# A change to a kernel

A Trainium2 kernel in Tile. Each change is traced through the code before it is run; then its result is given, and at the end why.

## The inputs

From the reference program:

~~~python
D_MODEL = 1024
BATCH = 1
SEQ = 512
DEPTH = 2
GRID_W = 64
ROPE_THETA = 10000.0
EPS = 1e-6
Q_BLOCK = 128
MLA_HEADS = 8
MLA_Q_LORA = 256
MLA_KV_LORA = 128
MLA_NOPE = 64
MLA_ROPE = 32
MLA_V = 64
MLA_QK = MLA_NOPE + MLA_ROPE
GQA_HEADS = 8
GQA_KV_HEADS = 2
GQA_HEAD_DIM = 64
POOL_WINDOWS = (2, 4, 8, 16)
POOL_GROUPS = 4
POOL_GROUP = 128
POOL_WIDTH = POOL_GROUPS * POOL_GROUP
N_BRANCH = 3
MLA_OUT = MLA_HEADS * MLA_V
GQA_OUT = GQA_HEADS * GQA_HEAD_DIM
D_FF = 2816
CONV_W = 3
IN_SIZES = (MLA_Q_LORA, MLA_KV_LORA, MLA_ROPE,
            GQA_HEADS * GQA_HEAD_DIM, GQA_KV_HEADS * GQA_HEAD_DIM, GQA_KV_HEADS * GQA_HEAD_DIM,
            POOL_WIDTH, N_BRANCH * D_MODEL)
IN_WIDTH = (MLA_Q_LORA + MLA_KV_LORA + MLA_ROPE
            + (GQA_HEADS + 2 * GQA_KV_HEADS) * GQA_HEAD_DIM
            + POOL_WIDTH + N_BRANCH * D_MODEL)
kernel_name = 'hybrid_mla_gqa_pool_convffn_encoder'
_drawn_inputs = setup_inputs
def setup_inputs(seed: int = 0) -> dict:
    key = jax.random.key(seed)
    ks = jax.random.split(key, 24)
    f32 = jnp.float32
    def dense(k, shape, fan_in):
        return jax.random.normal(k, shape, f32) * (fan_in ** -0.5)
    def gain(k, shape):
        return 1.0 + 0.1 * jax.random.normal(k, shape, f32)
    L = DEPTH
    conv_center = jnp.zeros((CONV_W, 1), f32).at[CONV_W // 2].set(1.0)
    return {
        'x': jax.random.normal(ks[0], (BATCH, SEQ, D_MODEL), f32),
        'attn_norm_g': gain(ks[1], (L, D_MODEL)),
        'w_in': dense(ks[2], (L, D_MODEL, IN_WIDTH), D_MODEL),
        'mla_q_norm_g': gain(ks[3], (L, MLA_Q_LORA)),
        'mla_w_uq': dense(ks[4], (L, MLA_Q_LORA, MLA_HEADS * MLA_QK), MLA_Q_LORA),
        'mla_kv_norm_g': gain(ks[5], (L, MLA_KV_LORA)),
        'mla_w_ukv': dense(ks[6], (L, MLA_KV_LORA, MLA_HEADS * (MLA_NOPE + MLA_V)), MLA_KV_LORA),
        'mla_q_head_g': gain(ks[7], (L, MLA_QK)),
        'mla_k_head_g': gain(ks[8], (L, MLA_QK)),
        'gqa_q_head_g': gain(ks[9], (L, GQA_HEAD_DIM)),
        'gqa_k_head_g': gain(ks[10], (L, GQA_HEAD_DIM)),
        'pool_w': dense(ks[11], (L, POOL_GROUPS, POOL_GROUP, POOL_GROUP), POOL_GROUP),
        'pool_scale': gain(ks[12], (L, POOL_WIDTH)),
        'w_branch_mla': dense(ks[13], (L, MLA_OUT, D_MODEL), MLA_OUT),
        'w_branch_gqa': dense(ks[14], (L, GQA_OUT, D_MODEL), GQA_OUT),
        'w_branch_pool': dense(ks[15], (L, POOL_WIDTH, D_MODEL), POOL_WIDTH),
        'w_out': dense(ks[16], (L, D_MODEL, D_MODEL), D_MODEL),
        'ffn_norm_g': gain(ks[17], (L, D_MODEL)),
        'ffn_w_up': dense(ks[18], (L, D_MODEL, 2 * D_FF), D_MODEL),
        'ffn_conv_w': conv_center[None] + 0.3 * jax.random.normal(ks[19], (L, CONV_W, 2 * D_FF), f32),
        'ffn_conv_b': 0.01 * jax.random.normal(ks[20], (L, 2 * D_FF), f32),
        'ffn_w_down': dense(ks[21], (L, D_FF, D_MODEL), D_FF),
    }
def setup_inputs(seed=0):
    import zlib
    import numpy as np
    out = dict(_drawn_inputs(seed))
    spreads = {}
    factors = {'mla_q_norm_g': 7.654,
     'mla_kv_norm_g': 4.207,
     'mla_q_head_g': 6.963,
     'mla_k_head_g': 6.554,
     'gqa_q_head_g': 8.0,
     'gqa_k_head_g': 8.0,
     'ffn_conv_b': 5.543}
    for name, (base, spread) in spreads.items():
        noise = np.random.default_rng([zlib.crc32(name.encode()), seed]).standard_normal(out[name].shape)
        drawn = base * np.exp(spread * noise) if base else spread * noise
        out[name] = __import__('jax').numpy.asarray(drawn.astype(out[name].dtype))
    for name, factor in factors.items():
        out[name] = (out[name] * factor).astype(out[name].dtype)
    return out
~~~

## The kernel

This version passes the check below. Parts that the changes do not touch are left out, as marked.

~~~python
import heapq
from contextlib import ExitStack
import numpy as np
import concourse.bass as bass
import concourse.tile as tile
from concourse import mybir
from concourse._compat import with_exitstack
F32 = mybir.dt.float32
F32R = mybir.dt.float32r
I32 = mybir.dt.int32
AF = mybir.ActivationFunctionType
ALU = mybir.AluOpType
AX = mybir.AxisListType
PSUM = bass.MemoryType.PSUM
P = 128
T = 512
D = 1024
KC = D // P
L = 2
EPS = 1e-6
GRID_W = 64
D_FF = 2816
FC = D_FF // P
WINDOWS = (2, 4, 8, 16)
SLOT = 512
NSLOT = 47
WIDE = 528
NWIDE = 5
RAW = 3
ALONE = 8
EXTRA = (("q", 2, (2, 5)), ("n", 2, (6, 7)), ("v", 1, (1, 3)))
SOONER = {1: 4 * KC, 0: 7 * KC}
SPARE = KC
LAG = {2: 1, 1: 4, 0: 8}
PRO = 0.47
MID = 5
PRE_A = 16
PRE_B = 8
LA, LAP, LAF = 3, 4, 6
SIZES = (2, 5, 5, 5, 5)
PLACE = ((0, 1), (2, 3, 4, 5), (0, 1), (2, 3, 4, 5), (0, 1))
KEEP = 3
FORMS = ("11", "12", "1", "22", "2", "4", "3")
SPOTS = ("22", "2", "4")
SKIP = (0, 3, 3, 3, 3)
FETCH = (30, 26, 22, 18)
NEXT = 8
EARLY = {0: (0,), 1: (1, 2), 2: (3,), 3: (4,), 4: (5,), 5: (6,)}
END = object()
RSQRT_BITS = 1597463007.0
SLACK = 35
PLAN = {"gqa": (-4.2, -1.0, -0.2, -0.3, 0.65, 2.411, 4.57, 32.003),
        "mla": (-6.2, -2.9, -1.0, -0.4, 0.64, 1.678, 1.82, 35.5)}
D_ROW, D_OUT, D_IN, D_LAT = 3.4, 3.2, 4.0, 9.0
D_SUM, D_FIRST = 2.0, (2.4, 2.4, 2.0, 2.4)
D_ISSUE, D_ADD = 0.9, 4.5
REST = 0.4
W_BIAS = 2.54
C_BIAS = 0.2
PRM_AG, PRM_FG, PRM_PS, PRM_CQ, PRM_CKV = 0, 8, 16, 20, 22
PRM_W0 = 23
PRM_W1 = PRM_W0 + 2 * FC
PRM_W2 = PRM_W1 + 2 * FC
PRM_B = PRM_W2 + 2 * FC
PRM_MQ = PRM_B + 2 * FC
NPRM = PRM_MQ + 2
C_ID, C_CG, C_SG, C_CM, C_SM, C_EDGE, C_GRP, C_SEL = 0, 128, 384, 640, 768, 896, 960, 1088
NCST = C_SEL + 16
def _order(br):
    r, lag = [], LAG[br]
    for m in range(KC + lag):
        r += [(k, pos.index(m)) for k, b, pos in EXTRA if b == br and m in pos]
        if m < KC:
            r.append(("g", m))
        if m >= lag:
            r.append(("b", m - lag))
    return r
WIDTHS = {"g": [T, T], "b": [T], "q": [384, 384], "n": [256], "v": [256]}
UNITS = {"g": KC, "b": 4, "q": 4, "n": 2, "v": 2}
def _widths():
    r = [384] * KC + [T] * 8 + [T] * KC + [288] * MID + [T] + [288] * (KC - MID)
    r = [("u" if KC + 3 <= n < KC + 6 else "p", wd) for n, wd in enumerate(r)]
    for br in (2, 1, 0):
        late = []
        for k, m in _order(br):
            added = k in "gb" and br == 0 or br == 1 and (k == "v" or k == "g" and 1 <= m <= 3)
            ws = [("u" if added else "p", wd) for wd in WIDTHS[k]]
            if k in "nv":
                late = ws
            else:
                r += ws[:1] + late + ws[1:]
                late = []
    return r + [("v", T)] * 6 + [("u", T)] * (2 * KC - 6)
def _groups():
    e = np.cumsum(SIZES)
    return [(int(b - n), int(b)) for n, b in zip(SIZES, e)]
def _dealt():
    starts = [len(SPOTS) * (c0 - SIZES[0]) + n for (c0, _), n in zip(_groups(), SKIP)]
    at = [0] * (len(SPOTS) * (FC - SIZES[0]))
    for g in range(1, len(SIZES)):
        a, n = starts[g], starts[g + 1 if g + 1 < len(SIZES) else g] - starts[g]
        units = KC * SIZES[g - 1]
        if not n:
            n = len(at) - a
            units -= KEEP * SIZES[g - 1]
        for s in range(n):
            at[a + s] = units * (s + 1) // n - units * s // n
    return at
def _ffn():
    toks, late, dealt = [], [], iter(_dealt())
    for g, (c0, c1) in enumerate(_groups()):
        for n, c in enumerate(range(c0, c1)):
            if g == 0:
                toks += [("u", c, 0), ("u", c, 1)]
                continue
            for f in FORMS:
                toks.append(("f", c, f))
                if f in SPOTS:
                    k = next(dealt)
                    toks += late[:k]
                    late = late[k:]
        late += [("d", g, m, i) for m in range(KC) for i in range(c1 - c0)]
    return toks + late
def _layer_units():
    r = _widths()
    for n in FETCH:
        r.insert(len(r) - n, ("next",))
    for tok in _ffn():
# ... lines 129 to 168 left out
        self.gen, self.total, self.done = gen, total, 0
# ... lines 170 to 182 left out
class Clock:
    SEM = 0.15
    def __init__(self):
        self.now, self.n, self.heap, self.busy = 0.0, 0, [], False
        self.fin, self.free, self.ready = 0.0, {}, {}
        self.source = self.last = None
    def at(self, dt, fn):
        heapq.heappush(self.heap, (self.now + dt, self.n, fn))
        self.n += 1
    def took(self, engine, cost):
        start = self.now + (0.0 if self.source is None else 0.13 if self.source == engine else self.SEM)
        self.free[engine] = max(start, self.free.get(engine, 0.0)) + cost
        self.last = engine
        self.fin = max(self.fin, self.free[engine])
    def pop(self):
        t, _, fn = heapq.heappop(self.heap)
        keep, self.now = self.now, t
        busy, self.busy = self.busy, True
        self.fin = t
        fn()
        self.busy = busy
        self.now = keep
    def to(self, t):
        if self.busy:
            return
        while self.heap and self.heap[0][0] <= max(t, self.now):
            self.pop()
        self.now = max(t, self.now)
    def done(self, *key):
        self.ready[key] = self.fin + self.SEM
# ... lines 213 to 217 left out
    def has(self, *keys):
        return all(self.ready.get(k, 1e9) <= self.now for k in keys)
    def chain(self, *steps, after=0.2):
        def go(n, source=None):
            if n == len(steps):
                return
            keys, fn = steps[n] if isinstance(steps[n], tuple) else ((), steps[n])
            late = [self.ready.get(k, self.now + 0.5) for k in keys]
            if late and max(late) > self.now:
                self.at(max(late) - self.now, lambda: go(n))
                return
            self.fin, self.source, self.last = self.now, source, None
            fn()
            source, self.source = self.last, None
            self.at(max(0.0, self.fin - self.now), lambda: go(n + 1, source))
        self.at(after, lambda: go(0))
# ... lines 234 to 239 left out
        self.ck, self.eng, self.kind, self.table = ck, eng, kind, 0
# ... lines 241 to 279 left out
def trunk(ctx: ExitStack, tc: tile.TileContext, x, w, prm, gb, cst, out):
    nc = tc.nc
    ctx.enter_context(tc.manual_schedule())
    ck = Clock()
    at, need, done, chain = ck.at, ck.need, ck.done, ck.chain
    V, A, G = Engine(ck, nc.vector, "DVE"), Engine(ck, nc.scalar, "ACT"), Engine(ck, nc.gpsimd, "Pool")
    PE, SY = nc.tensor, nc.sync
# ... lines 287 to 316 left out
    def soonest(*tags):
# ... lines 318 to 320 left out
        return min(tags, key=lambda t: banks[t][0])
    def free(tag):
        heapq.heappush(banks[tag], ck.fin + ck.SEM)
    def f(ap):
        return ap.bitcast(F32)
# ... lines 326 to 332 left out
    def w_dma():
        i = st["dma"]
        t = rawp.tile([P, 1024], F32, tag="raw", name=f"raw{i}") if kinds[i] == 0 else slot("raw")
        SY.dma_start(t[:, :swidth[i]], w[int(soff[i]):int(soff[i + 1])].rearrange("(p c) -> p c", p=P))
# ... lines 337 to 345 left out
    def w_free(i):
# ... lines 347 to 352 left out
        at(ck.fin - ck.now, go)
# ... lines 354 to 357 left out
    def by_transfer(hi, lo, r):
        A.activation(hi, r, AF.Copy)
        A.activation(lo, f(hi), AF.Copy, scale=-1.0)
        ck.free["Pool"] = max(ck.free.get("Pool", 0.0), ck.fin + ck.SEM)
        ck.took("Pool", D_ISSUE)
        nc.gpsimd.dma_start(f(lo), r, accum_op=ALU.add)
        ck.fin += D_ADD
    def w_split():
# ... lines 366 to 377 left out
        ck.fin = ck.now
        if kind == "u":
            by_transfer(hi[:, :wd], lo[:, :wd], r)
        else:
# ... lines 382 to 385 left out
            e = V if j < KC + 3 or kind == "v" else G if wd == 256 else pick(W_BIAS, ck.fin + ck.SEM)
            ck.free[e.kind] = max(ck.free.get(e.kind, 0.0), ck.fin + ck.SEM)
# ... lines 388 to 396 left out
    def w_form(j, form, pi, own=False):
# ... lines 398 to 400 left out
        ck.fin = ck.now
# ... lines 402 to 429 left out
    def pick(bias, t=0.0):
        t = max(t, ck.now)
# ... lines 432 to 444 left out
    def mm(o, lhsT, rhs, start, stop, again=False):
        PE.matmul(o, lhsT=lhsT, rhs=rhs, start=start, stop=stop, skip_group_check=again)
        n = rhs.shape[-1]
        ck.to(ck.now + (n / 2400.0 + 0.0133 if st["ffn"] else max(0.107, n / 2370.0)))
    def turn(o, src):
        PE.transpose(o, src, ident)
        ck.to(ck.now + 0.107)
    def mm3(o, lh, ll, rh, rl, start, stop, again=False):
        mm(o, lh, rh, start, False, again)
        mm(o, lh, rl, False, False, again)
        mm(o, ll, rh, False, stop, again)
# ... lines 456 to 469 left out
        steps = []
# ... lines 471 to 493 left out
    def rsqrt_steps(a, n, key, eng=None):
        if n == 8:
            return [lambda: G.tensor_tensor(a, a, bc(mhalf, [P, 8]), ALU.pow), lambda: done(*key)]
# ... lines 497 to 505 left out
        return [guess, *[lambda to=to: newton(to) for to in (y, y, a)], lambda: done(*key)]
# ... lines 507 to 512 left out
    def norm_finish(gen, out, force=False):
        if gen not in parts or not (force or ck.ready.get(("prt", gen), 1e9) + D_FIRST[gen] <= ck.now):
# ... lines 515 to 517 left out
        mm(s2[:, :16], C[:, C_GRP:C_GRP + P], parts.pop(gen), True, True)
# ... lines 519 to 531 left out
    def copy(out, in_, psum=True, bias=C_BIAS):
# ... lines 533 to 535 left out
        act = max(ck.now, ck.free.get("ACT", 0.0)) + 0.09 + 0.00084 * n
        dve = max(ck.now, ck.free.get("DVE", 0.0)) + 0.07 + (0.00105 if psum else 0.00053) * n
# ... lines 538 to 564 left out
    def layer(l, sq, xsrc):
# ... lines 566 to 571 left out
        at(0.5 if l else 8.0, lambda: SY.dma_start(gt[:, :512], gb[l].partition_broadcast(P)))
# ... lines 573 to 596 left out
        def tok_major(banks, wd, between=None):
            for kc in range(KC):
# ... lines 599 to 602 left out
                if st["use"] <= 2:
                    order = ((HH, wh), (HH, wl), (HL, wh)) if kc == 0 else ((HH, wh), (HL, wh), (HH, wl))
                    for n, (x_, w_) in enumerate(order):
                        for b in range(4):
                            mm(banks[b][:, :wd], x_[:, kc, b * P:b * P + P], w_[:, :wd], kc + n == 0, False)
# ... lines 608 to 653 left out
        def pool_steps(g, acc, tag):
# ... lines 655 to 673 left out
            def mix():
# ... lines 675 to 683 left out
                chain(*tail, after=ck.fin - ck.now)
# ... lines 685 to 697 left out
        def lat_turn():
# ... lines 699 to 703 left out
            def put(b):
                SY.dma_start(d[b], trs[b][:, :384])
                ck.fin = ck.now + (D_OUT if b == 3 else 0.1)
            def get(j):
                to = slot("tf")
                src = d.rearrange("b (i f) (c t) -> c f (b i) t", i=4, t=32)
                for c in range(4):
                    SY.dma_start(to[32 * c:32 * c + 32, :T].rearrange("f (g t) -> f g t", t=32), src[4 * j + c])
                chain(*split(lat[j][0][:, :T], lat[j][1][:, :T], to[:, :T], col(PRM_CQ + j)),
                      lambda: done("latT", l, j), after=D_LAT)
                ck.fin = ck.now + 1.5
# ... lines 715 to 721 left out
        VG, KAB = [], []
# ... lines 723 to 726 left out
        for j in range(2):
            KAB.append((slot("ka", F32R), slot("kb", F32R)))
# ... lines 729 to 736 left out
        def gq_square(b):
# ... lines 738 to 743 left out
            chain(sums, after=ck.fin - ck.now + 0.1)
        def gq_rope(b):
# ... lines 746 to 751 left out
            chain(add, lambda: done("gqr", l, b), after=ck.fin - ck.now)
# ... lines 753 to 782 left out
        def gk_evac():
            for b in range(4):
                A.activation(gkn[:, b * P:b * P + P], kvb[b][:, 0:P], AF.Copy, scale=rtok(b))
            chain(*rope_steps(heads(gk1), heads(gkn), *(
                bc(tabs[1][:, o:o + 256].rearrange("p (b f) -> p b f", b=4)[:, :, None, :], [P, 4, 2, 64])
                for o in (0, 256)), [P, 4, 2, 64], 32, V), lambda: done("gkr", l), after=ck.fin - ck.now)
# ... lines 789 to 799 left out
        def kv_evac(b):
# ... lines 801 to 810 left out
            chain(lo, after=ck.fin - ck.now + 0.1)
        chain(gk_evac, gk_square, gk_sum, *rsqrt_steps(ssr[:, 32:40], 8, ("ssk", l)), ([("gkr", l)], gk_norm))
        chain(*[lambda b=b: kv_evac(b) for b in range(4)], after=2.0)
        def gk_turn():
# ... lines 815 to 817 left out
            def hi():
                for j in range(2):
                    ka, kb = KAB[j]
                    js = slice(64 * j, 64 * j + 64)
                    A.activation(ka[0:64, :T], kT[js], AF.Copy)
                    A.activation(ka[64:128, :T], f(ka[0:64, :T]), AF.Copy)
            def lo():
                for j in range(2):
                    ka, kb = KAB[j]
                    js = slice(64 * j, 64 * j + 64)
                    V.tensor_tensor(kb[0:64, :T], kT[js], f(ka[0:64, :T]), ALU.subtract)
# ... lines 829 to 832 left out
        def gates(br, okey, odst, mode):
# ... lines 834 to 843 left out
            def branch(m):
# ... lines 845 to 860 left out
                def fin():
                    SY.dma_start(XM[:, m, :], xsrc[m])
# ... lines 863 to 867 left out
                else:
                    mh, ml = slot("mgh", F32R), slot("mgl", F32R)
                    merged[m] = (mh, ml)
                    chain(product, add, *split(mh[:, :T], ml[:, :T], XM[:, m, :]), fin)
# ... lines 872 to 1021 left out
        def block_turn(what, h, srcs, n):
# ... lines 1023 to 1029 left out
            def put():
                SY.dma_start(d, tr[:, :P * n])
                ck.fin = ck.now + D_OUT
            def get():
                for j in range(n):
                    SY.dma_start(to[32 * j:32 * j + 32, :T].rearrange("f (i c) -> f i c", i=4),
                                 d.rearrange("(i f) (j c) -> j f i c", i=4, j=n)[j])
                ck.fin = ck.now + D_IN
                if n == 3:
                    G.memset(to[96:128, :T], 1.0 if what == "tk" else 0.0)
                done(what, l, h)
            return turn_blocks, put, get
        def mla_turn(what, h):
            m = (MQ if what == "tq" else MK)[h // 4]
            chain(([("mq" if what == "tq" else "mk", l, h // 4)], lambda: None),
                  *block_turn(what, h, [(0, 4, m[:, :, h % 4, :])], 3), after=0.0)
        def attention(kind, fill, okey, odst):
            gqa = kind == "gqa"
            hs, ot = {}, []
            def key(*k):
                return (kind, l) + k
            def t_q(h):
                if gqa:
                    return t_pair(h) if h % 2 == 0 else None
                s = hs.setdefault(h, {})
                need(("tq", l, h))
                qf = turned.pop(("tq", h))
                qa, qb = s["qa"], s["qb"] = slot("qa", F32R), slot("qb", F32R)
                def lo():
                    G.tensor_tensor(qb[:, :T], qf[:, :T], f(qa[:, :T]), ALU.subtract)
                    done(*key("q", h))
                chain(lambda: A.activation(qf[:, :T], qf[:, :T], AF.Copy, scale=gcol),
                      lambda: A.activation(qa[:, :T], qf[:, :T], AF.Copy), lo, after=0.0)
            def t_pair(h):
                if h:
                    need(("tp", l, h))
                    tp = turned.pop(("tp", h))[:, :T]
                else:
                    tp = ps("mi")
                    for b in range(4):
                        need(("gqn", l, b))
                        turn(tp[:, b * P:b * P + P], gqo[b][:, :P])
                need(("kab", l))
                steps = []
                for i in range(2):
                    s = hs[h + i] = {}
                    s["ka"], s["kb"] = KAB[h // 4]
                    qa, qb = s["qa"], s["qb"] = slot("qa", F32R), slot("qb", F32R)
                    own, other = slice(64 * i, 64 * i + 64), slice(64 - 64 * i, P - 64 * i)
                    def hi(qa=qa, qb=qb, own=own):
                        V.memset(f(qb[64:128, :T]), 0.0)
                        A.activation(qa[own, :T], tp[own], AF.Copy)
                    def lo(i=i, qa=qa, qb=qb, own=own, other=other):
                        (G if h else V).tensor_tensor(qa[other, :T], tp[own], f(qa[own, :T]), ALU.subtract)
                        if i == 1 and h == 0:
                            free("mi")
                        A.activation(qb[0:64, :T], qa[own, :T], AF.Copy)
                        done(*key("q", h + i))
                    steps.append((hi, lo))
                chain(steps[0][0], steps[1][0], steps[0][1], steps[1][1])
            def go_turn(h):
                if not gqa:
                    mla_turn("tq", h)
                    mla_turn("tk", h)
                elif h in (2, 4, 6):
                    chain(([("gqn", l, b) for b in range(4)], lambda: None),
                          *block_turn("tp", h, [(b, 1, gqo[b][:, None, 64 * h:64 * h + P]) for b in range(4)], 4),
                          after=0.0)
            def t_k(h):
                if gqa:
                    return
                s = hs.setdefault(h, {})
                need(("tk", l, h))
                kf = turned.pop(("tk", h))
                ka, kb = s["ka"], s["kb"] = slot("kh", F32R), slot("kl", F32R)
                def hi():
                    A.activation(ka[:, :T], kf[:, :T], AF.Copy)
                    done(*key("kh", h))
                def lo():
                    G.tensor_tensor(kb[:, :T], kf[:, :T], f(ka[:, :T]), ALU.subtract)
                    done(*key("kl", h))
                chain(hi, lo, after=0.0)
            def s_max(h, b):
                s = hs[h]
                need(key("q", h))
                if not gqa:
                    need(key("kh", h))
# ... lines 1117 to 1128 stand in the diff
            def probs(h, k):
                s = hs[h]
                need(key("m", h), key("q", h))
                if not gqa:
                    need(key("kl", h))
                tag = soonest("ST", "mi")
                sc = ps(tag)
                kb_ = slice(k * P, k * P + P)
                if gqa:
                    mm(sc, s["ka"][:, kb_], s["qa"][:, :T], True, False)
                    mm(sc, s["kb"][:, kb_], s["qb"][:, :T], False, True)
                else:
                    mm(sc, s["kb"][:, kb_], s["qa"][:, :T], True, False)
                    mm(sc, s["ka"][:, kb_], s["qb"][:, :T], False, False)
                    mm(sc, s["ka"][:, kb_], s["qa"][:, :T], False, True)
                ph, pl = slot("ph", F32R), slot("pl", F32R)
                s["p", k] = (ph, pl)
                def ex():
                    A.activation(sc, sc, AF.Exp)
                def hi():
                    copy(ph[:, :T], sc)
                    done(*key("ph", h, k))
                def lo():
                    V.tensor_tensor(pl[:, :T], sc, f(ph[:, :T]), ALU.subtract)
                    done(*key("pl", h, k))
                def rest():
                    if k == 0:
                        s["t"] = slot("vt", F32R)
                        A.activation(s["t"][:, :T], sc, AF.Copy, scale=vals(h, k)[1])
                    else:
                        t = s["t"][:, :T]
                        V.scalar_tensor_tensor(t, sc, vals(h, k)[1], f(t),
                                               ALU.mult, ALU.add)
                    free(tag)
                    if k == 3:
                        done(*key("t", h))
                chain(ex, hi, lo, ([("vg", l, k) if gqa else ("vm", l, k, h // 4)], rest))
            def vals(h, k):
                if gqa:
                    need(("vg", l, k))
                    vh, v0 = VG[k]
                    return vh[:, h // 4, :], v0[:, h // 4:h // 4 + 1]
                need(("vm", l, k, h // 4))
                vh, v0 = VM[k, h // 4]
                return vh[:, h % 4, :], v0[:, h % 4:h % 4 + 1]
            def av_hi(h, k):
                s = hs[h]
                need(key("ph", h, k))
                if k == 0:
                    s["av"] = ps("AV")
                mm(s["av"], vals(h, k)[0], s["p", k][0][:, :T], k == 0, False)
            def av_lo(h, k):
                s = hs[h]
                need(key("pl", h, k))
                mm(s["av"], vals(h, k)[0], s.pop(("p", k))[1][:, :T], False, False)
            def av_rest(h):
                s = hs[h]
                need(key("t", h))
                mm(s["av"], unit, s["t"][:, :T], False, True)
                o_out(h)
            def o_out(h):
                s = hs.pop(h)
                if h % 2 == 0:
                    ot[:] = [slot("oraw"), slot("osum")]
                raw, sums = ot
                js = slice(64 * (h % 2), 64 * (h % 2) + 64)
                def in_order(o, src):
                    if not gqa or h > 1:
                        o = o.rearrange("p (b i t) -> p i b t", b=4, i=4)
                        src = src.rearrange("p (i b t) -> p i b t", b=4, i=4)
                    A.activation(o, src, AF.Copy)
                def copies():
                    in_order(sums[js, :T], s["av"][64:128])
                    in_order(raw[js, :T], s["av"][0:64])
                    free("AV")
                def add():
                    if h == 7:
                        V.scalar_tensor_tensor(raw[:, :T], sums[:, :T], keep, raw[:, :T], ALU.mult, ALU.add)
                        return
                    for j in (0, 64):
                        G.memset(sums[j:j + 1, :T], 0.0)
                    G.tensor_tensor(raw[:, :T], raw[:, :T], sums[:, :T], ALU.add)
                steps = [copies]
# ... lines 1212 to 1227 left out
            for h in range(8):
                p0 = 4.0 * (h - 1)
                plan += [(p0 + tq, t_q, (h,)), (p0 + tk, t_k, (h,))]
                if h > gqa:
# ... lines 1232 to 1236 left out
            plan.sort(key=lambda z: z[0])
            def stretch(p):
                return p if p > 0 else PRO * p
            def waits(fn, h, k=None):
                if fn is go_turn:
                    return [], None
                if fn is t_q:
                    if gqa and h == 0:
                        return [("gqn", l, b) for b in range(4)], "mi"
                    return [] if gqa and h % 2 else [("tp" if gqa else "tq", l, h)], None
                if fn is t_k:
                    return [("tk", l, h)] * (not gqa), None
                if fn is s_max:
                    return [key("q", h)] + [key("kh", h)] * (not gqa), "S"
                if fn is probs:
                    return [key("m", h), key("q", h)] + [key("kl", h)] * (not gqa), ("ST", "mi")
                if fn is av_hi:
                    return [key("ph", h, k)], "AV" if k == 0 else None
                return [key("t", h)] if fn is av_rest else [key("pl", h, k)], None
            def waiting(fn, *args):
                keys, tag = waits(fn, *args)
                tags = (tag,) if isinstance(tag, str) else tag or ()
                return not ck.has(*keys) or bool(tags) and not any(banks[t] and banks[t][0] <= ck.now for t in tags)
            f0, first = fill.done, plan[0][0]
            for pos, fn, args in plan:
                spare = SPARE if gqa and not (args[0] == 7 and fn in (av_hi, av_lo, av_rest)) else 0
# ... lines 1263 to 1272 left out
        def beside(now, br):
            yield from now
# ... lines 1275 to 1292 left out
        attention("gqa", fa, "og", ogqa)
# ... lines 1294 to 1347 left out
        fin = {}
# ... lines 1349 to 1382 left out
        def plain(c, part):
# ... lines 1384 to 1391 left out
            for i, _ in enumerate(feat_major(acc, G2)):
                norm_finish(G2, fin, n == 2 and i == 6)
            u = slot("u")
            def scale():
                V.tensor_tensor(u[:, :T], acc, fin["rbc"][:, :T], ALU.mult)
# ... lines 1397 to 1399 left out
        def product(c, name):
# ... lines 1401 to 1422 left out
            def aside(dst, key, tag=None):
                def go():
# ... lines 1425 to 1427 left out
                    done(key, l, c)
# ... lines 1429 to 1435 left out
            def scale(t):
                return [([("rbc", G2)], lambda: V.tensor_tensor(t[:, :T], t[:, :T], fin["rbc"][:, :T], ALU.mult))]
# ... lines 1438 to 1458 left out
        def out_half(n):
            ts = slice(256 * n, 256 * n + 256)
            V.tensor_tensor(XM[:, KC - 1, ts], two[n][:, :256], XM[:, KC - 1, ts], ALU.add)
            (SY, nc.scalar)[n].dma_start(out[KC - 1][:, ts], XM[:, KC - 1, ts])
        def down(g, m, i):
# ... lines 1464 to 1493 left out
            def resid():
                V.tensor_tensor(XM[:, m, :], acc, XM[:, m, :], ALU.add)
                free(tag)
                if ends:
                    SY.dma_start(out[m] if last else xsp[m], XM[:, m, :])
# ... lines 1499 to 1526 left out
    for kc in range(KC):
        SY.dma_start(XM[:, kc, :], x[kc])
        w_dma()
    SY.dma_start(C, cst)
    SY.dma_start(prms[0][:, PRM_W0:], prm[0][:, PRM_W0:])
    for l in range(1, L):
        SY.dma_start(prms[l], prm[l])
# ... lines 1534 to 1674 left out
~~~

## The check

Each version is built for the chip and then run in the instruction-level simulator with its race detector on. The run must end, and the outputs must be finite and agree with the reference within bounds. A version can fail by a data race, a semaphore race, a deadlock, NaN or inf, wrong values, a read of memory that it has not written, or a refusal by the build. The simulator fills memory that was never written with NaN and refuses most reads of bytes that still belong to an earlier tile. Tile gives a tile its slot at its first write; tiles of one tag take their slots in the order in which the code first writes them, while other ready work may be reordered; a deadlock over slots is found when the kernel is built. The race detector takes semaphore waits and drains, with what follows from them, as order. Queue order serves between TensorE's matmuls and transposes, except in the row-tile case below; on another engine it does not order a compute instruction's write after an earlier compute instruction's read, whatever the distance. It also counts as data races, when nothing orders them, two engines on one PSUM bank and 32-partition quadrant, reads included; two matmuls from different row tiles of one tiling mode into one bank and quadrant; and two Pool instructions in which different Q7 cores both read or both write the same 16 partitions, the cores being counted from each operand's start partition. A wait on an engine's compute instruction covers its earlier compute instructions. Most reads of SBUF or PSUM bytes last written under another tensor's name are refused, padding included.

## Change 1, to the kernel above

~~~diff
--- before.py
+++ after.py
@@ -1117,12 +1117,12 @@
                 if b == 0:
                     s["nm"] = small("nm", [P, 4], F32R)
                 sc = ps("S")
-                mm(sc, s["qa"][:, b:T:4], s["ka"][:, :T], True, True)
+                mm(sc, s["qa"][:, b * P:b * P + P], s["ka"][:, :T], True, True)
                 def red():
                     V.tensor_reduce(s["nm"][:, b:b + 1], sc, AX.X, ALU.max, negate=True)
                     free("S")
                 def row():
-                    nc.scalar.dma_start(f((s["qb"][64:65] if gqa else s["qa"][96:97])[:, :T]), f(s["nm"]))
+                    nc.scalar.dma_start(f((s["qb"][64:65] if gqa else s["qa"][96:97])[:, :T].rearrange("o (b p) -> (o p) b", b=4)), f(s["nm"]))
                     ck.fin = ck.now + D_ROW
                     done(*key("m", h))
                 chain(red, *[row] * (b == 3))
~~~

### Trace

1. The hunk holds two edits.
 - `s_max` stationary operand: `s["qa"][:, b:T:4]` becomes `s["qa"][:, b * P:b * P + P]`. It touches `qa`, the "S" bank and, through `red`, column b of `nm`.
 - `row` destination: `[:, :T]` of row 64 of `qb` (gqa) or row 96 of `qa` (mla) gains `.rearrange("o (b p) -> (o p) b", b=4)`. Source `nm` [128, 4], the scalar queue, tags and the "m" key are unchanged.

2. Stationary slice. b=0 gives columns 0..127, b=1 gives 128..255, b=3 gives 384..511. Each is 128 columns of F32R with unit step, inside T=512. The output `sc` is [128, 512] fp32, 2 KiB, one bank. Start and stop stay True, True. The operand is legal, and the four blocks cover every token once.

3. Which column of `qa` sits where? Before, partition p of block b held column 4p+b of `qa`, so `nm` read in order p, b gave index 4p+b = column, and a flat row `[1, 512]` received it in order. Now partition p of block b holds column 128b+p of `qa`. `nm[p, b]` must reach row element 128b+p. In `probs`, `qa[:, :T]` and `qb[:, :T]` are moving operands in the same column order, so the flat row must be in that column order still.

4. Does the new view name the right elements? `b=4` makes p=128; the pair (p, b) names element 128b+p. Sample: p=0, b=0 → 0; p=5, b=2 → 261; p=127, b=3 → 511. As arithmetic, the permutation matches step 3 exactly. Wrong token order is ruled out if the view is accepted as flat addresses.

5. Is the view a legal SBUF access pattern? The row slice is dim 0 = o, one partition, count 1, stepping one row of the tensor; dim 1 = 512 elements with step 1. The rearrangement splits dim 1 into b (step 128, count 4) and p (step 1, count 128), then joins o with p into the leading dim. For o and p to join as ordinary strides, o's step would have to be 128 elements; it is a whole row of `qb`, at least 512 elements. Only dropping o because its count is 1 permits the join, and then dim 0 is [1, 128], a partition axis that steps one element.

6. What does that dim 0 mean? The Trainium skill on DMA says the DGE takes the partition from dim 0 only and applies later dims inside that partition's row. The row lives in one partition, 64 or 96. A leading dim of 128 would name partitions, and 64+128 or 96+128 exceeds 128. The intended meaning, 128 positions along one partition, cannot be carried by dim 0. The SBUF page likewise asks dim 0 to step exactly one row for compute operands, and the DMA page records the compiler refusing the plain transposed form.

7. Compare the printed rearrangements of on-chip tiles: `to[32 * c:32 * c + 32, :T].rearrange("f (g t) -> f g t", t=32)` and `"f (i c) -> f i c"` keep the partition dim alone in front. Those that permute across the leading dim, such as `"b (i f) (c t) -> c f (b i) t"`, act on the scratch `d`, where the leading dim is only an address step. So this view is of a new kind.

8. The last dim is also new: b steps 128 elements, so each run is one 4-byte element, 512 of them. The DMA page says a strided last dim lowers to one descriptor per element. 512 is below the 65,535 per-engine limit, so no hang follows from the count. The builder may object to such a pattern as well; no printed line shows an allowance around it.

9. Ordering around the row. `row` runs at b == 3 after `red` in the same chain; it reads `nm` after four column writes, and overwrites row 96 of `qa` after the four `s_max` matmuls read it. Tile tracks these accesses, and `probs` needs `key("m", h)`. The semaphores are generated, so no new race appears. The four columns of `nm` are all written before the read, and `ck.fin = ck.now + D_ROW` affects only the planned order.

10. Weighing. The matmul edit and the permutation are sound in arithmetic. The fault is the destination view: a partition dim folded with a free dim, met when the first `s_max` with b == 3 is built. The most likely outcome is a refusal during the build, in the regrouping or the DMA pattern check. If the builder instead accepts a one-element leading step as plain addresses, the values are right and the version passes; mis-addressing is a lesser possibility. The forecast is a build refusal.

Verdict before the run: the build refuses it (chance of passing: 33 in 100).

### Result

The version was refused by the build.

~~~text
ValueError: I-1348: neuron-cc cannot compile the DMA traced at kernel.py:1125. Its destination access pattern on qb_153_1248 is [[1, 128], [128, 4], [1, 1]] ([step, count] in elements, after Bass reshaped it to match the other side), starting at element 32768. Dim 0 has a step of 1, but dim 0 on SB visits partitions, which are 512 elements apart in this tensor. To stay inside one partition, make that partition dim 0 with a count of 1 and put the steps in later dims, for example tile[p : p + 1, :].rearrange("o (a b) -> o a b", b=...). To visit several partitions, step a multiple of 512 elements, or issue one DMA for each step of dim 0.
  line 1672, in kernel: r = run_bass_kernel_spmd(nc, [arrays], core_ids=[0])
~~~

## Trying a fix

Steps 5 and 6 found this fault. The refused pattern [[1, 128], [128, 4], [1, 1]] on `qb_153_1248` is their folded `(o p)` at line 1125: dim 0 steps 1, a partition 512. Four contiguous row pieces, one per block, keep dim 0 on the partition.

~~~diff
--- before.py
+++ after.py
@@ -1123,5 +1123,7 @@
                     free("S")
                 def row():
-                    nc.scalar.dma_start(f((s["qb"][64:65] if gqa else s["qa"][96:97])[:, :T].rearrange("o (b p) -> (o p) b", b=4)), f(s["nm"]))
+                    to = s["qb"][64:65] if gqa else s["qa"][96:97]
+                    for j in range(4):
+                        nc.scalar.dma_start(f(to[:, j * P:j * P + P]), f(s["nm"][:, j:j + 1]))
                     ck.fin = ck.now + D_ROW
                     done(*key("m", h))
~~~

Each destination is now one partition with 128 adjacent elements, and column j of `nm` lands at 128j+p, the column order that `probs` reads. The unpatched kernel already copied a [128, 4] source into a [1, 512] row, so a [128, 1] source into [1, 128] should build. The new risks are the reshaping of a one-element last dim and four transfers where one stood; `block_turn` already fills one tile by several transfers, so both weigh little. Chance of passing: 85 in 100.

The patched version passed the check.

The run confirms that a destination with the single partition in front builds, and that column j at 128j + p gives right values without a race; the patched version was not run on a chip. The patch cures the fault for the check and keeps both halves of the change. It gives up the single transfer: four now stand in a row at `b == 3`. A single transfer through `"o (b p) -> o p b"` may be another mend; it was not built or run.

## Why change 1 failed

The rule is the message's own: dim 0 of an operand on SB visits partitions, so it must step whole partition rows, and positions inside one partition belong in later dims. The Trainium skill on DMA says the same of the DGE.

Before the change the destination was the plain slice `[:, :T]` of one row, with its single partition alone in front. The stationary slice `b:T:4` had already put the columns of `qa` in the order in which `nm` is read, so no view had to permute them.

On a chip. The build refuses this version, so no program exists and nothing reaches a chip.

The trace in hindsight. Steps 5 and 6 decided it, and steps 3 and 4 hold: the passing run of the patched version uses the same element mapping. Step 8's one-element runs fit the pattern, and the message does not complain of them.

Step 10 left open that the builder might take the leading step as plain addresses; the message settles that it does not. Step 9 could not be tested on the refused version. The patched version, which reads the same four columns of `nm` and writes the same row in four pieces, ran without a race. No second fault was named.

To carry over. When a DMA's SBUF side is rearranged, write out the [step, count] list and check that dim 0 still steps whole partition rows; a one-partition axis must stay in front with count 1, not be merged with a free axis.
